# A change to a kernel

A Trainium2 kernel in raw Bass. Each change is traced through the code before it is run; then its result is given, and at the end why.

## The inputs

From the reference program:

~~~python
D_MODEL = 2048
BATCH = 1
SEQ = 256
DEPTH = 2
N_A_LAYERS = DEPTH // 2
N_B_LAYERS = DEPTH - N_A_LAYERS
CONV_WIDTH = 31
CONV_DIM = D_MODEL
HEAD_DIM = 128
N_HEADS = D_MODEL // HEAD_DIM
ATTN_DIM = N_HEADS * HEAD_DIM
DILATED_GROUPS = ((128, 1), (512, 4), (2048, 16))
N_GROUPS = len(DILATED_GROUPS)
BLOCK = 128
N_BUCKETS = 32
MAX_EXACT = N_BUCKETS // 2
MAX_DISTANCE = 2048
EPS = 1e-6
kernel_name = "yoco_conformer_dilated_hybrid"
_drawn_inputs = setup_inputs
def setup_inputs(seed: int = 0) -> dict:
    key = jax.random.key(seed)
    ks = jax.random.split(key, 16)
    f32 = jnp.float32
    D, E = D_MODEL, CONV_DIM
    nrm = lambda k, shape, scale: jax.random.normal(k, shape, f32) * scale
    return {
        "x": nrm(ks[0], (BATCH, SEQ, D), 1.0),
        "a_norm": 1.0 + nrm(ks[1], (N_A_LAYERS, D), 0.02),
        "a_w_in": nrm(ks[2], (N_A_LAYERS, D, 3 * E), D ** -0.5),
        "a_conv_w": nrm(ks[3], (N_A_LAYERS, CONV_WIDTH, E), CONV_WIDTH ** -0.5),
        "a_conv_b": nrm(ks[4], (N_A_LAYERS, E), 0.02),
        "a_ln_g": 1.0 + nrm(ks[5], (N_A_LAYERS, E), 0.02),
        "a_ln_b": nrm(ks[6], (N_A_LAYERS, E), 0.02),
        "a_w_out": nrm(ks[7], (N_A_LAYERS, E, D), E ** -0.5),
        "kv_norm": 1.0 + nrm(ks[8], (D,), 0.02),
        "w_kv": nrm(ks[9], (D, 2 * N_GROUPS * ATTN_DIM), D ** -0.5),
        "b_norm": 1.0 + nrm(ks[10], (N_B_LAYERS, D), 0.02),
        "b_w_in": nrm(ks[11], (N_B_LAYERS, D, (N_GROUPS + 1) * ATTN_DIM), D ** -0.5),
        "b_w_out": nrm(ks[12], (N_B_LAYERS, ATTN_DIM, D), ATTN_DIM ** -0.5),
        "rel_bias": nrm(ks[13], (N_BUCKETS, N_HEADS), 0.2),
        "final_norm": 1.0 + nrm(ks[14], (D,), 0.02),
    }
def setup_inputs(seed=0):
    import zlib
    import numpy as np
    out = dict(_drawn_inputs(seed))
    spreads = {}
    factors = {'a_norm': 5.271,
     'a_conv_b': 3.67,
     'a_ln_g': 6.616,
     'a_ln_b': 7.917,
     'kv_norm': 8.0,
     'b_norm': 8.0,
     'rel_bias': 3.376,
     'final_norm': 2.785}
    for name, (base, spread) in spreads.items():
        noise = np.random.default_rng([zlib.crc32(name.encode()), seed]).standard_normal(out[name].shape)
        drawn = base * np.exp(spread * noise) if base else spread * noise
        out[name] = __import__('jax').numpy.asarray(drawn.astype(out[name].dtype))
    for name, factor in factors.items():
        out[name] = (out[name] * factor).astype(out[name].dtype)
    return out
~~~

## The kernel

This version passes the check below. Parts that the changes do not touch are left out, as marked.

~~~python
import math
from contextlib import ExitStack
import concourse.bass as bass
from concourse import mybir
import numpy as np
F32 = mybir.dt.float32
F32R = mybir.dt.float32r
ALU = mybir.AluOpType
ACT = mybir.ActivationFunctionType
AX = mybir.AxisListType
P = 128
S = 256
D = 2048
KT = D // P
TT = S // P
HEADS = D // P
GROUPS = ((128, 1), (512, 4), (2048, 16))
NG = len(GROUPS)
TAPS = 31
BUCKETS = 32
MAX_DISTANCE = 2048
EPS = 1e-6
MASKED = -1e30
SCALE = float(P) ** -0.5
SLAB = 2048
HALF = SLAB // 2
CHUNK = 512
CHUNKS = D // CHUNK
RKT = 4
BIAS_W = 2 * S
A_NORM, KV_NORM, B_NORM, CONV_B, LN_G, LN_B = range(6)
VECTORS = 6
TAP_BLOCKS, TAP_REST = divmod(TAPS * KT, P)
class Stream:
    def __init__(self, base, count, per_turn, ring, half_ring, lo_base):
        self.base, self.count, self.per_turn = base, count, per_turn
        self.ring, self.half_ring, self.lo_base = ring, half_ring, lo_base
    def slot(self, j):
        return RAW_SLOTS - self.ring + j % self.ring
    def half_slot(self, half):
        return HALF_SLOTS - self.half_ring + half % self.half_ring
    def slabs_before(self, turn):
        return self.base + turn * self.per_turn
    def mm_halves(self, turn, half):
        return 2 * self.base + turn * (2 * self.per_turn) + (half + 1)
    def lo_halves(self, turn, half):
        return self.lo_base + turn * (2 * self.per_turn) + (half + 1)
    def last_half(self, j):
        return 2 * j + 1
    def half_before(self, turn, half):
        return half - self.half_ring
class HeadStream(Stream):
    def half_slot(self, half):
        return 0 if half == 2 * V_FIRST else super().half_slot(half)
    def half_before(self, turn, half):
        return half - self.half_ring * (2 if half == 2 * self.per_turn - 1 else 1)
    def last_half(self, j):
        j, before = j % self.per_turn, j // self.per_turn
        return (2 * j + 1 if j < V_FIRST else v_half(j - V_FIRST, 1)) + 2 * self.per_turn * before
class LastStream(Stream):
    def half_slot(self, half):
        return half % self.half_ring
    def half_before(self, turn, half):
        return half - self.half_ring if turn or half >= NG else -self.half_ring
RAW_SLOTS, HALF_SLOTS = 5, 6
U_RING = 4
PAIR_TAPS = 26
SEEDED_FROM = 2
ACC_BANKS = (4, 5, 7)
MEAN_SLAB, SQUARE_SLOT, VAR_SLAB, STD_SLOT = 8, 10, 11, 13
SPREAD = 8
OUT_SPLIT = 1216
TILE = 2 * (S + SPREAD)
Y_LOOP_SLABS = (4, 11, 14)
Z_SLAB = 2 * NG
V_FIRST = 2 * NG + 1
PART = KT * S
AB = Stream(0, 2 * KT, 4, 4, 4, 0)
ZS = Stream(AB.base + AB.count, KT, 4, 4, 4, AB.lo_base + 2 * AB.count)
A_OUT = Stream(ZS.base + ZS.count, CHUNKS * KT // RKT, KT // RKT, 4, 4, ZS.lo_base + 2 * ZS.count)
QKV = HeadStream(A_OUT.base + A_OUT.count, HEADS * (3 * NG + 1), 3 * NG + 1, 5, 5, 0)
B_OUT = LastStream(QKV.base + QKV.count, A_OUT.count, A_OUT.per_turn, 4, 4, A_OUT.lo_base + 2 * A_OUT.count)
def v_half(g, part):
    return 2 * V_FIRST + part * NG + g
def fills(stream, slot):
    n = 0
    for s in (AB, ZS, A_OUT, QKV, B_OUT):
        if s is stream:
            return n
        if slot >= RAW_SLOTS - s.ring:
            n += s.count // s.ring
def positive(eng, sem, value):
    if not isinstance(value, int) or value > 0:
        eng.wait_ge(sem, value)
def build(nc, x, a_norm, a_w_in, a_conv_w, a_conv_b, a_ln_g, a_ln_b, a_w_out, kv_norm, w_kv, b_norm,
          b_w_in, b_w_out, rel_bias, final_norm, bucket_rows, out):
    ctx = ExitStack()
    with ctx:
        def sb(name, shape, dt=F32):
            return ctx.enter_context(nc.sbuf_tensor(name, shape, dt))
        def shared(*tensors):
            with ExitStack() as early:
                return [early.enter_context(nc.sbuf_tensor(n, s, d)) for n, s, d in tensors]
        def sem(name):
            return ctx.enter_context(nc.semaphore(name))
# ... lines 106 to 123 left out
        (mem_y,) = shared(("mem_y", [P, 2 * PART], F32R))
        xn, u, b_sig, odd_taps, ch_sum, ln_std = shared(
            ("xn", [P, TT, D], F32), ("u", [P, U_RING, TAPS - 1 + S], F32), ("b_sig", [P, 2, S], F32),
            ("odd_taps", [P, S], F32), ("ch_sum", [P, 4, S], F32), ("ln_std", [P, S], F32))
        rows = y2[:, :, :].rearrange("p (t k) s -> p t (k s)", t=TT)
        squares = xn[:, :, :].rearrange("p t (b k s) -> p (t b) k s", b=2, s=S)
        q_t = sb("q_t", [P, NG, S])
        k_t = sb("k_t", [P, NG, S])
        r_row = sb("r_row", [P, S])
        rk_row = sb("rk_row", [P, S])
        v_rows = sb("v_rows", [P, TT, NG * P])
        prob = sb("prob", [P, NG * 3 * P])
        prob_t = sb("prob_t", [P, NG, 3 * P])
        bias = sb("bias", [P, NG, S])
        z_t = sb("z_t", [P, S])
        z_tanh = sb("z_tanh", [P, S])
        z_gate = sb("z_gate", [P, S])
        diag = prob[:, 0:TT * P].rearrange("p (t k) -> p t k", t=TT)
        anti = prob[:, TT * P:2 * TT * P].rearrange("p (t k) -> p t k", t=TT)
        def act_a(kt, part):
            first = kt * TILE + part * (S + SPREAD)
            return mem_a[:, first:first + S]
        def act_b(kt, part):
            first = kt * TILE + part * (S + SPREAD)
            return mem_b[:, first:first + S]
        def y_in(kt, part):
            first = part * PART + kt * S
            return mem_y[:, first:first + S]
        def y2_in(kt, part):
            first = part * PART + kt * S
            return mem_b[:, first:first + S]
        bank = [ctx.enter_context(nc.psum_tensor(f"bank{i}", [P, 512], F32)) for i in range(8)]
# ... lines 156 to 161 left out
        bias_dram = nc.dram_tensor("bias_dram", [HEADS, NG * BIAS_W], F32, kind="Internal")
        resid_dram = nc.dram_tensor("resid_dram", [P, TT, D], F32, kind="Internal")
# ... lines 164 to 178 left out
        q_copied, kz_copied = sem("q_copied"), sem("kz_copied")
# ... lines 180 to 189 left out
        x1_added, x1_squared, x1_summed, resid_stored = (
            sem("x1_added"), sem("x1_squared"), sem("x1_summed"), sem("resid_stored"))
        x1_std, x1_rstd, x1_turned = sem("x1_std"), sem("x1_rstd"), sem("x1_turned")
        kv_hi, kv_lo, qb_hi, qb_lo = sem("kv_hi"), sem("kv_lo"), sem("qb_hi"), sem("qb_lo")
        bias_loaded, bias_added, max_ready, exp_done = (
            sem("bias_loaded"), sem("bias_added"), sem("max_ready"), sem("exp_done"))
        scores_done, v_copied = sem("scores_done"), sem("v_copied")
        z_tanh_ready, z_gate_ready = sem("z_tanh_ready"), sem("z_gate_ready")
        row_maxed, rden_ready, prob_ready, prob_turned, prob_copied = (
            sem("row_maxed"), sem("rden_ready"), sem("prob_ready"), sem("prob_turned"), sem("prob_copied"))
        attended, y2_ready, y2_hi, y2_lo = sem("attended"), sem("y2_ready"), sem("y2_hi"), sem("y2_lo")
        resid_in, gain_in = sem("resid_in"), sem("gain_in")
        x2_added, x2_squared, x2_summed, x2_std, x2_rstd = (
# ... lines 203 to 216 left out
        v_scale = stat[:, 26:28]
        mean_sq = stat[:, 28:30]
        def vector(which, kt):
            return vectors[:, which, kt:kt + 1]
        def load_slab(sp, stream, turn, j, src):
            slot = stream.slot(j)
            if isinstance(turn, int) and turn == 0 and j < stream.ring:
                before = {id(AB): None, id(ZS): AB, id(A_OUT): ZS, id(QKV): A_OUT, id(B_OUT): QKV}[id(stream)]
                if before is not None:
                    last = before.last_half(before.count + j - stream.ring) + 1
                    sp.wait_ge(lo_dve if before is QKV else lo_pool, before.lo_base + last)
            else:
                sp.wait_ge(lo_dve if stream is QKV else lo_pool,
                           stream.lo_halves(turn, stream.last_half(j - stream.ring)))
            sp.dma_start(raw[:, slot, :], src).then_inc(raw_in[slot], 16)
        def split_hi(act, stream, turn, j, halves=(0, 1)):
            slot = stream.slot(j)
            loads = fills(stream, slot) + j // stream.ring + 1
            for half in (2 * j + n for n in halves):
                part = (half % 2) * HALF
                if half % 2 == 0:
                    act.wait_ge(raw_in[slot], 16 * (turn * (stream.per_turn // stream.ring) + loads))
                positive(act, mm_done, stream.mm_halves(turn, stream.half_before(turn, half)))
                nc.scalar.activation(w_hi[:, stream.half_slot(half), :], raw[:, slot, part:part + HALF],
                                     ACT.Copy).then_inc(hi_done, 1)
        def split_lo(eng, stream, turn, j, done, halves=(0, 1)):
            slot = stream.slot(j)
            for half in (2 * j + n for n in halves):
                part = (half % 2) * HALF
                eng.wait_ge(hi_done, stream.mm_halves(turn, half))
                eng.tensor_tensor(w_lo[:, stream.half_slot(half), :], raw[:, slot, part:part + HALF],
                                  w_hi[:, stream.half_slot(half), :].bitcast(F32),
                                  ALU.subtract).then_inc(done, 1)
        def split_hi_v(act, h, g, part):
            slot, half = QKV.slot(V_FIRST + g), v_half(g, part)
            if part == 0:
                act.wait_ge(raw_in[slot], 16 * (h * (QKV.per_turn // QKV.ring) + fills(QKV, slot)
                                                + (V_FIRST + g) // QKV.ring + 1))
            act.wait_ge(mm_done, QKV.mm_halves(h, QKV.half_before(h, half)))
            nc.scalar.activation(w_hi[:, QKV.half_slot(half), :], raw[:, slot, part * HALF:(part + 1) * HALF],
                                 ACT.Copy).then_inc(hi_done, 1)
        def split_lo_v(dve, h, g, part):
            slot, half = QKV.slot(V_FIRST + g), v_half(g, part)
            dve.wait_ge(hi_done, QKV.mm_halves(h, half))
            nc.vector.tensor_tensor(w_lo[:, QKV.half_slot(half), :], raw[:, slot, part * HALF:(part + 1) * HALF],
                                    w_hi[:, QKV.half_slot(half), :].bitcast(F32), ALU.subtract).then_inc(lo_dve, 1)
        def project_v(pe, h, part):
            first = QKV.half_slot(v_half(0, part))
            pe.wait_ge(lo_dve, QKV.lo_halves(h, v_half(NG - 1, part)))
            for k in range(KT // 2):
                kt = part * (KT // 2) + k
                v_hi = w_hi[:, first:first + NG, k * P:(k + 1) * P]
                v_lo = w_lo[:, first:first + NG, k * P:(k + 1) * P]
                for t in range(TT):
                    x_h, x_l = (act_a(kt, n)[:, t * P:(t + 1) * P] for n in (0, 1))
                    dst = bank[5 + t][:, 0:NG * P].rearrange("p (g d) -> p g d", g=NG)
                    nc.tensor.matmul(dst, x_h, v_hi, start=(kt == 0), stop=False)
                    nc.tensor.matmul(dst, x_h, v_lo, start=False, stop=False)
                    mm = nc.tensor.matmul(dst, x_l, v_hi, start=False, stop=(kt == KT - 1))
            mm.then_inc(mm_done, NG)
        def project(pe, stream, turn, j, dst, source, source_ready=None):
            for half in (2 * j, 2 * j + 1):
                project_tiles(pe, stream, turn, half, range(KT // 2), dst, source, source_ready).then_inc(mm_done, 1)
        def project_tiles(pe, stream, turn, half, tiles, dst, source, source_ready=None, piece_ready=None):
# ... lines 281 to 312 left out
        def turned(kt):
            return bank[4 + 2 * (kt // RKT % 2) + kt % RKT // 2][:, (kt % 2) * S:(kt % 2 + 1) * S]
        def acc_of(c, k):
            return bank[ACC_BANKS[c % 3]][:, (k % 2) * S:(k % 2 + 1) * S]
        def taps_before(c):
            return sum(TAPS + 1 if n < SEEDED_FROM else TAPS - 1 for n in range(c))
# ... lines 319 to 340 left out
        def out_slab(w, c, q):
            return w.rearrange("(kt p) n -> p kt n", p=P)[:, q * RKT:(q + 1) * RKT, c * CHUNK:(c + 1) * CHUNK]
        def head_slab(j, first_col):
            if j < NG:
                return kv_cols[:, :, bass.ds(first_col + 2 * j * D, P)]
            if j < V_FIRST:
                return q_cols[:, :, bass.ds(first_col + (j - NG) * D, P)]
            return kv_cols[:, :, bass.ds(first_col + (2 * (j - V_FIRST) + 1) * D, P)]
# ... lines 349 to 384 left out
            def load_bias(first):
                src = bass.AP(bias_dram, first, [[1, P], [BIAS_W, NG], [1, S]])
                sp.dma_start(bias[:, :, :], src).then_inc(bias_loaded, 16)
# ... lines 388 to 453 left out
        def _(act):
# ... lines 455 to 486 left out
            def gate_b(turn, n):
                act.wait_ge(mm_done, AB.mm_halves(turn, 4 * n + 3))
                positive(act, u_ready, 2 * turn + n - 1)
                nc.scalar.activation(b_sig[:, n, :], bank[2 * n + 1][:, 0:S], ACT.Sigmoid).then_inc(b_gated, 1)
            def gate_z(c):
                if c == 0:
                    act.wait_ge(vec_stored, 16)
                act.wait_ge(mm_done, ZS.mm_halves(c // 4, 2 * (c % 4) + 1))
                nc.scalar.activation(gate[:, c, :], bank[c % 4][:, 0:S], ACT.Silu).then_inc(gate_ready, 1)
            def seed_taps(c):
                act.wait_ge(u_ready, c + 1)
                act.wait_ge(taps_ready, 1)
                positive(act, tap_done, taps_before(c - 2))
                for k in range(2):
                    acc, tap = acc_of(c, k), taps[:, k, c:c + 1]
                    src = u[:, c % U_RING, k:k + S]
                    if k == 0:
                        nc.scalar.activation(acc, src, ACT.Identity, bias=vector(CONV_B, c),
                                             scale=tap).then_inc(seeded, 1)
                    else:
                        nc.scalar.activation(acc, src, ACT.Copy, scale=tap).then_inc(seeded, 1)
# ... lines 508 to 531 left out
            for kt in range(KT + 1):
# ... lines 533 to 539 left out
                if kt > 0:
                    act.wait_ge(y_ready, kt)
                    nc.scalar.activation(y_in(kt - 1, 0), y_stage[(kt - 1) % 3], ACT.Copy).then_inc(y_hi, 1)
                if kt in Y_LOOP_SLABS:
                    j = Y_LOOP_SLABS.index(kt)
                    split_hi(act, A_OUT, 0, j)
                    gate_z(KT - 3 + j)
            def square_rows(c, t):
                cols = slice(c * CHUNK, (c + 1) * CHUNK)
                act.wait_ge(x1_added, TT * c + t + 1)
                positive(act, x1_squared, TT * c + t)
                nc.scalar.activation(sq_scrap[:, :], x_sb[:, t, cols], ACT.Square,
                                     accum_out=sq_part[:, t, c:c + 1]).then_inc(x1_squared, 1)
            def input_hi(c):
                act.wait_ge(x1_turned, c + 1)
                for kt in range(RKT * c, RKT * (c + 1)):
                    nc.scalar.activation(act_a(kt, 0)[:, ::-1], turned(kt), ACT.Copy,
                                         scale=vector(KV_NORM, kt)).then_inc(kv_hi, 1)
                for kt in range(RKT * c, RKT * (c + 1)):
                    act.wait_ge(kv_lo, 2 * (kt // 2 + 1))
                    nc.scalar.activation(act_b(kt, 0), turned(kt), ACT.Copy,
                                         scale=vector(B_NORM, kt)).then_inc(qb_hi, 1)
            for n in range(3, A_OUT.count):
                c, q = divmod(n, A_OUT.per_turn)
# ... lines 564 to 577 left out
            for t in range(TT):
                act.wait_ge(x1_summed, t + 1)
                nc.scalar.activation(std[:, t:t + 1], sq_sum[:, t:t + 1], ACT.Sqrt, bias=eps,
                                     scale=1.0 / D).then_inc(x1_std, 1)
            input_hi(CHUNKS - 1)
            def copy_q(h, j):
                act.wait_ge(mm_done, QKV.mm_halves(h, 2 * j + 1))
                nc.scalar.activation(q_t[:, j - NG, :], bank[j % 2][:, 0:S], ACT.Copy).then_inc(q_copied, 1)
            def tanh_gate(h):
                act.wait_ge(kz_copied, (h + 1) * (NG + 1))
                nc.scalar.activation(z_tanh[:, :], z_t[:, :], ACT.Tanh, scale=0.5).then_inc(z_tanh_ready, 1)
            def copy_v(h):
                act.wait_ge(mm_done, QKV.mm_halves(h, v_half(NG - 1, 1)))
                for t in range(TT):
                    nc.scalar.activation(v_rows[:, t, :], bank[5 + t][:, 0:NG * P], ACT.Copy,
                                         scale=v_scale[:, t:t + 1]).then_inc(v_copied, 1)
            def exps(h):
                act.wait_ge(max_ready, h + 1)
                nc.scalar.activation(prob[:, 0:NG * P], prob[:, 0:NG * P], ACT.Exp, bias=neg_max[:, 0:1],
                                     accum_out=den[:, 0:1]).then_inc(exp_done, 1)
                nc.scalar.activation(prob[:, NG * P:], prob[:, NG * P:], ACT.Exp, bias=neg_max[:, 1:2],
                                     accum_out=den[:, 1:2]).then_inc(exp_done, 1)
            def copy_probs(h):
                act.wait_ge(prob_turned, h + 1)
                for g in range(NG):
                    nc.scalar.activation(prob_t[:, g, :], bank[2 + g][:, 0:3 * P], ACT.Copy).then_inc(prob_copied, 1)
            def split_vs(h):
                for part in range(2):
                    for g in range(NG):
                        split_hi_v(act, h, g, part)
                    if part == 0:
                        copy_q(h, 2 * NG - 1)
            for j in range(2, V_FIRST):
                split_hi(act, QKV, 0, j)
                if NG <= j - 2:
                    copy_q(0, j - 2)
                if j == 4:
                    act.wait_ge(table_set, 3)
                    nc.scalar.activation(scrap, eps, ACT.Exp).then_inc(table_set, 1)
            split_vs(0)
            act.wait_ge(v_scale_ready, 1)
            with act.Fori(1, HEADS) as h:
                for j in range(V_FIRST):
# ... lines 621 to 624 left out
                        copy_v(h - 1)
                        tanh_gate(h - 1)
                    if j == 2:
                        copy_probs(h - 1)
                    if NG <= j - 2:
                        copy_q(h, j - 2)
                split_vs(h)
            last = HEADS - 1
            def y2_his(tiles):
                for kt in tiles:
                    nc.scalar.activation(y2_in(kt, 0), y2[:, kt, :], ACT.Copy).then_inc(y2_hi, 1)
            split_hi(act, B_OUT, 0, 0)
            split_hi(act, B_OUT, 0, 1, halves=(0,))
            act.wait_ge(y2_ready, last)
            tanh_gate(last)
            y2_his(range(KT // 2))
# ... lines 641 to 648 left out
            act.wait_ge(y2_ready, HEADS)
            nc.scalar.activation(y2_in(last, 0), y2[:, last, :], ACT.Copy).then_inc(y2_hi, 1)
            def square_out(c, t):
                act.wait_ge(x2_added, TT * c + t + 1)
                if c > 0:
                    act.wait_ge(x2_squared, TT * (c - 1) + t + 1)
                nc.scalar.activation(bank[4 + t][:, :], resid[:, t, c * CHUNK:(c + 1) * CHUNK], ACT.Square,
                                     accum_out=sq_part[:, t, c:c + 1]).then_inc(x2_squared, 1)
# ... lines 657 to 666 left out
            for t in range(TT):
                square_out(CHUNKS - 1, t)
                act.wait_ge(x2_summed, t + 1)
                nc.scalar.activation(std[:, t:t + 1], sq_sum[:, t:t + 1], ACT.Sqrt, bias=eps,
                                     scale=1.0 / D).then_inc(x2_std, 1)
                act.wait_ge(x2_rstd, t + 1)
                act.wait_ge(gained, TT * (CHUNKS - 1) + t + 1)
# ... lines 674 to 678 left out
        def _(dve):
# ... lines 680 to 682 left out
            def scale_rows(t, std_sem, rstd_sem, normed_sem):
                dve.wait_ge(std_sem, t + 1)
                nc.vector.reciprocal(rstd[:, t:t + 1], std[:, t:t + 1]).then_inc(rstd_sem, 1)
                dve.wait_ge(rstd_sem, t + 1)
                for cols in (slice(0, D // 2), slice(D // 2, D)):
                    nc.vector.tensor_scalar(xn[:, t, cols], x_sb[:, t, cols], rstd[:, t:t + 1], None,
                                            ALU.mult).then_inc(normed_sem, 1)
# ... lines 690 to 733 left out
            def taps_up_to(end):
                for n in range(done_taps[0], end):
                    c, k = n // TAPS, n % TAPS
                    tap(c, k)
                    if k == TAPS - 1 and c % 4 == 3:
                        q = c // 4
                        dve.wait_ge(tap_done, taps_before(c + 1))
                        nc.vector.tensor_reduce(ch_sum[:, q, :], conv[:, 4 * q:4 * q + 4, :].rearrange("p k s -> p s k"),
                                                AX.X, ALU.add).then_inc(ch_summed, 1)
                done_taps[0] = end
            def glu(c):
                dve.wait_ge(b_gated, c + 1)
                if c >= U_RING:
                    dve.wait_ge(tap_done, taps_before(c - U_RING + 1))
                nc.vector.tensor_tensor(u[:, c % U_RING, TAPS - 1:], bank[2 * (c % 2)][:, 0:S], b_sig[:, c % 2, :],
                                        ALU.mult).then_inc(u_ready, 1)
            def copy_vec(g):
                dve.wait_ge(vec_made, g + 1)
                nc.vector.tensor_copy(bias_vec[:, g * BIAS_W:(g + 1) * BIAS_W], bank[6 + g % 2][0:HEADS, :]
                                      ).then_inc(vec_copied, 1)
# ... lines 754 to 792 left out
            def wait_chunk(stream, c, t, first_done):
                if c == CHUNKS - 1 and t == 0:
                    dve.wait_ge(first_done, 1)
                else:
                    dve.wait_ge(mm_done, stream.mm_halves(c, 2 * stream.per_turn - 1))
            def sum_squares(t, squared_sem, summed_sem):
                dve.wait_ge(squared_sem, TT * (CHUNKS - 1) + t + 1)
                nc.vector.tensor_reduce(sq_sum[:, t:t + 1], sq_part[:, t, :], AX.X, ALU.add).then_inc(summed_sem, 1)
            def add_layer0(c, t):
                wait_chunk(A_OUT, c, t, a_first_done)
                cols = x_sb[:, t, c * CHUNK:(c + 1) * CHUNK]
                nc.vector.tensor_tensor(cols, bank[2 * (c % 2) + t][:, :], cols, ALU.add).then_inc(x1_added, 1)
            def input_lo(c):
                for kt in range(RKT * c, RKT * (c + 1)):
                    dve.wait_ge(kv_hi, 2 * (kt // 2 + 1))
                    nc.vector.scalar_tensor_tensor(
                        out=act_a(kt, 1)[:, ::-1], in0=turned(kt), scalar=vector(KV_NORM, kt),
                        in1=act_a(kt, 0)[:, ::-1].bitcast(F32), op0=ALU.mult, op1=ALU.subtract).then_inc(kv_lo, 1)
                for kt in range(RKT * c, RKT * (c + 1)):
                    dve.wait_ge(qb_hi, 2 * (kt // 2 + 1))
                    nc.vector.scalar_tensor_tensor(
                        out=act_b(kt, 1), in0=turned(kt), scalar=vector(B_NORM, kt),
                        in1=act_b(kt, 0).bitcast(F32), op0=ALU.mult, op1=ALU.subtract).then_inc(qb_lo, 1)
            for c in range(CHUNKS - 1):
                for t in range(TT):
# ... lines 818 to 830 left out
            for t in range(TT):
                nc.vector.tensor_scalar(diag[:, t, :], ident[:, :], rstd[:, t:t + 1], None,
                                        ALU.mult).then_inc(diag_ready, 1)
                nc.vector.tensor_scalar(anti[:, t, ::-1], ident[:, :], rstd[:, t:t + 1], None,
                                        ALU.mult).then_inc(diag_ready, 1)
            nc.vector.tensor_scalar(q_scale, rstd, SCALE, None, ALU.mult).then_inc(r_rows_copied, 1)
            dve.wait_ge(r_rows_made, 1)
            nc.vector.tensor_scalar(r_row[:, :], bank[2][:, 0:S], float(D), None, ALU.mult).then_inc(r_rows_copied, 1)
            nc.vector.tensor_scalar(rk_row[:, ::-1], bank[2][:, 0:S], float(D), None,
                                    ALU.mult).then_inc(r_rows_copied, 1)
            dve.wait_ge(r_rows_made, 2)
            nc.vector.tensor_scalar(v_scale, bank[3][:, 0:TT], float(D), None, ALU.mult).then_inc(v_scale_ready, 1)
            input_lo(CHUNKS - 1)
            dve.wait_ge(r_rows_copied, 3)
            def scale_head(h, j):
                dst, row = (k_t[:, j, :], rk_row) if j < NG else (z_t[:, :], r_row)
                dve.wait_ge(mm_done, QKV.mm_halves(h, 2 * j + 1))
                if j == Z_SLAB:
                    dve.wait_ge(z_gate_ready, h + 1)
                nc.vector.tensor_tensor(dst, bank[j % 2][:, 0:S], row[:, :], ALU.mult).then_inc(kz_copied, 1)
            def biased_scores(h):
                dve.wait_ge(scores_done, h + 1)
                dve.wait_ge(bias_loaded, 16 * (h + 1))
                nc.vector.scalar_tensor_tensor(
                    out=prob[:, 0:NG * P].rearrange("p (g k) -> p g k", g=NG),
                    in0=bank[2][:, 0:NG * P].rearrange("p (g k) -> p g k", g=NG), scalar=q_scale[:, 0:1],
                    in1=bias[:, :, 0:P], op0=ALU.mult, op1=ALU.add).then_inc(bias_added, 1)
                nc.vector.scalar_tensor_tensor(
                    out=prob[:, NG * P:NG * P + 2 * S].rearrange("p (g k) -> p g k", g=2),
                    in0=bank[3][:, 0:2 * S].rearrange("p (g k) -> p g k", g=2), scalar=q_scale[:, 1:2],
                    in1=bias[:, 0:2, :], op0=ALU.mult, op1=ALU.add).then_inc(bias_added, 1)
                nc.vector.scalar_tensor_tensor(
                    out=prob[:, NG * P + 2 * S:], in0=bank[4][:, 0:S], scalar=q_scale[:, 1:2],
                    in1=bias[:, 2, :], op0=ALU.mult, op1=ALU.add).then_inc(bias_added, 1)
                for t, cols in enumerate((prob[:, 0:NG * P], prob[:, NG * P:])):
                    dve.wait_ge(bias_added, 3 * h + (1 if t == 0 else 3))
                    nc.vector.tensor_reduce(row_max[:, t:t + 1], cols, AX.X, ALU.max).then_inc(row_maxed, 1)
                dve.wait_ge(row_maxed, 2 * (h + 1))
                nc.vector.tensor_scalar(neg_max, row_max, -1.0, None, ALU.mult).then_inc(max_ready, 1)
            def normalise(h):
                dve.wait_ge(exp_done, 2 * (h + 1))
                nc.vector.reciprocal(rden, den).then_inc(rden_ready, 1)
                dve.wait_ge(rden_ready, h + 1)
                for t, cols in enumerate((prob[:, 0:NG * P], prob[:, NG * P:])):
                    nc.vector.tensor_scalar(cols, cols, rden[:, t:t + 1], None, ALU.mult).then_inc(prob_ready, 1)
            def gated(h, dst):
                dve.wait_ge(z_tanh_ready, h + 1)
                nc.vector.scalar_tensor_tensor(out=z_gate[:, :], in0=z_tanh[:, :], scalar=1.0, in1=z_t[:, :],
                                               op0=ALU.add, op1=ALU.mult).then_inc(z_gate_ready, 1)
                dve.wait_ge(z_gate_ready, h + 2)
                dve.wait_ge(attended, h + 1)
                nc.vector.scalar_tensor_tensor(out=dst, in0=bank[7][:, 0:S], scalar=0.5, in1=z_gate[:, :],
                                               op0=ALU.mult, op1=ALU.mult).then_inc(y2_ready, 1)
            def split_vs(h):
                for part in range(2):
                    for g in range(NG):
                        split_lo_v(dve, h, g, part)
                        if (g, part) == (0, 1):
                            scale_head(h, Z_SLAB)
            for j in range(2, V_FIRST):
                split_lo(dve, QKV, 0, j, lo_dve)
                if j - 2 < NG:
                    scale_head(0, j - 2)
            split_vs(0)
            with dve.Fori(1, HEADS) as h:
                head_before = dve.snap(h - 1)
                for j in range(V_FIRST):
                    split_lo(dve, QKV, h, j, lo_dve)
                    if 0 <= j - 2 < NG:
                        scale_head(h, j - 2)
                    if j == 0:
                        biased_scores(h - 1)
                        normalise(h - 1)
                    if j == 5:
                        dve.wait_ge(resid_stored, 16)
                        gated(h - 1, y2[:, bass.ds(head_before, 1), :].rearrange("p a s -> p (a s)"))
                split_vs(h)
            last = HEADS - 1
            def y2_los(tiles):
                for kt in tiles:
                    dve.wait_ge(y2_hi, kt + 1)
                    nc.vector.tensor_tensor(y2_in(kt, 1), y2[:, kt, :], y2_in(kt, 0).bitcast(F32),
                                            ALU.subtract).then_inc(y2_lo, 1)
            biased_scores(last)
            y2_los(range(KT // 2))
            normalise(last)
            y2_los(range(KT // 2, last))
            gated(last, y2[:, last, :])
            dve.wait_ge(y2_hi, HEADS)
            nc.vector.tensor_tensor(y2_in(last, 1), y2[:, last, :], y2_in(last, 0).bitcast(F32),
                                    ALU.subtract).then_inc(y2_lo, 1)
            def add_layer1(c, t):
                wait_chunk(B_OUT, c, t, b_first_done)
                cols = resid[:, t, c * CHUNK:(c + 1) * CHUNK]
                nc.vector.tensor_tensor(cols, bank[2 * (c % 2) + t][:, :], cols, ALU.add).then_inc(x2_added, 1)
            def gain_columns(c, t):
                cols = slice(c * CHUNK, (c + 1) * CHUNK)
                dve.wait_ge(x2_added, TT * c + t + 1)
                nc.vector.tensor_tensor(rows[:, t, cols], resid[:, t, cols], gain_row[:, cols],
                                        ALU.mult).then_inc(gained, 1)
            def rstd_out(t):
                dve.wait_ge(x2_std, t + 1)
                nc.vector.reciprocal(rstd[:, t:t + 1], std[:, t:t + 1]).then_inc(x2_rstd, 1)
                dve.wait_ge(x2_rstd, t + 1)
            def scale_out(t):
                cols = rows[:, t, 0:OUT_SPLIT]
                nc.vector.tensor_scalar(cols, cols, rstd[:, t:t + 1], None, ALU.mult).then_inc(out_ready, 1)
            dve.wait_ge(resid_in, 16)
            dve.wait_ge(gain_in, 16)
# ... lines 940 to 958 left out
        def _(pe):
            pe.wait_ge(consts, 3)
            def turn_rows(t, normed, turned):
                for kt in range(KT):
                    if kt % (KT // 2) == 0:
                        pe.wait_ge(normed, 2 * t + kt // (KT // 2) + 1)
                    if (t, kt) == (0, KT // 2):
                        pe.wait_ge(rows_in, VECTORS * 16)
                        nc.tensor.transpose(turned_vectors, vector_rows[:, :],
                                            ident[0:VECTORS * KT, 0:VECTORS * KT]).then_inc(rows_turned, 1)
                    if (t, kt) == (0, KT - 2):
                        pe.wait_ge(param_ready, 1)
                    nc.tensor.transpose(bank[kt // 2][:, (kt % 2) * S + t * P:(kt % 2) * S + (t + 1) * P],
                                        xn[:, t, kt * P:(kt + 1) * P], ident[:, :]).then_inc(turned, 1)
# ... lines 973 to 1003 left out
            for n in range(KT):
# ... lines 1005 to 1009 left out
                if n == MEAN_SLAB:
                    pe.wait_ge(vec_copied, NG)
                    for q in range(4):
                        pe.wait_ge(ch_summed, q + 1)
                        mm = nc.tensor.matmul(bank[6][:, 0:S], mean_w[:, :], ch_sum[:, q, :], start=(q == 0), stop=(q == 3))
                    mm.then_inc(mean_ready, 1)
                if n == VAR_SLAB:
                    for q in range(4):
                        pe.wait_ge(sq_summed, q + 1)
                        mm = nc.tensor.matmul(bank[7][:, 0:S], mean_w[:, :], ch_sum[:, q, :], start=(q == 0), stop=(q == 3))
                    mm.then_inc(var_ready, 1)
            def turn_x1(c):
                pe.wait_ge(x1_added, TT * (c + 1))
                positive(pe, qb_lo, RKT * (c - 1))
                for kt in range(RKT * c, RKT * (c + 1)):
                    for t in range(TT):
                        mm = nc.tensor.transpose(turned(kt)[:, t * P:(t + 1) * P], x_sb[:, t, kt * P:(kt + 1) * P],
                                                 ident[:, :])
                mm.then_inc(x1_turned, 1)
            for c in range(CHUNKS):
                if c < 2:
# ... lines 1031 to 1045 left out
            for t in range(TT):
                mm = nc.tensor.matmul(bank[2][:, t * P:(t + 1) * P], mean_w[:, :], diag[:, t, :], start=True, stop=True)
            mm.then_inc(r_rows_made, 1)
            for t in range(TT):
                mm = nc.tensor.matmul(bank[3][:, t:t + 1], anti[:, TT - 1 - t, :], mean_w[:, 0:1], start=True, stop=True)
            mm.then_inc(r_rows_made, 1)
            project_tiles(pe, QKV, 0, 2, range(KT // 2), bank[1], act_a)
            project_tiles(pe, QKV, 0, 1, range(before_last - KT // 2, KT // 2), bank[0], act_a, kv_lo).then_inc(mm_done, 2)
            project_tiles(pe, QKV, 0, 3, range(KT // 2), bank[1], act_a).then_inc(mm_done, 1)
            def scores(h):
                pe.wait_ge(kz_copied, h * (NG + 1) + NG)
                pe.wait_ge(q_copied, (h + 1) * NG)
                for g in range(NG):
                    nc.tensor.matmul(bank[2][:, g * P:(g + 1) * P], q_t[:, g, 0:P], k_t[:, g, P:2 * P],
                                     start=True, stop=True)
                for g in range(NG):
                    dst = bank[3][:, g * S:(g + 1) * S] if g < 2 else bank[4][:, 0:S]
                    mm = nc.tensor.matmul(dst, q_t[:, g, P:2 * P], k_t[:, g, :], start=True, stop=True)
                mm.then_inc(scores_done, 1)
            def turn_probs(h):
                pe.wait_ge(prob_ready, 2 * (h + 1))
                for g in range(NG):
                    late = NG * P + g * S
                    for n, col in enumerate((g * P, late + P, late)):
                        mm = nc.tensor.transpose(bank[2 + g][:, n * P:(n + 1) * P], prob[:, col:col + P], ident[:, :])
                mm.then_inc(prob_turned, 1)
            def attend(h):
                pe.wait_ge(prob_copied, NG * (h + 1))
                pe.wait_ge(v_copied, TT * (h + 1))
                for g in range(NG):
                    nc.tensor.matmul(bank[7][:, 0:S], v_rows[:, 1, g * P:(g + 1) * P], prob_t[:, g, 0:S],
                                     start=(g == 0), stop=False)
                for g in range(NG):
                    mm = nc.tensor.matmul(bank[7][:, P:S], v_rows[:, 0, g * P:(g + 1) * P], prob_t[:, g, S:S + P],
                                          start=False, stop=(g == NG - 1))
                mm.then_inc(attended, 1)
            def head_slab_product(h, j, ready=None):
                if j == 0:
                    pe.wait_ge(kz_copied, h * (NG + 1))
                elif j == 1:
                    pe.wait_ge(q_copied, h * NG)
                elif j - 2 < NG:
                    pe.wait_ge(kz_copied, h * (NG + 1) + (j - 1))
                else:
                    pe.wait_ge(q_copied, h * NG + (j - 1 - NG))
                project(pe, QKV, h, j, bank[j % 2], act_a if j < NG else act_b, ready)
            def head_values_and_scores(h):
                project_v(pe, h, 0)
                scores(h)
                project_v(pe, h, 1)
            for j in range(2, V_FIRST):
# ... lines 1097 to 1107 left out
            for c in range(CHUNKS):
                if c >= 2:
                    pe.wait_ge(x2_added, TT * (c - 1))
                if c == 1:
                    pe.wait_ge(prob_copied, NG * HEADS)
                if c == 0:
                    pe.wait_ge(kz_copied, HEADS * (NG + 1))
                for q in range(B_OUT.per_turn - (c == CHUNKS - 1)):
                    out_project(pe, B_OUT, c, q, bank[2 * (c % 2):2 * (c % 2) + 2], y2_in, y2_lo if c == 0 else None)
# ... lines 1117 to 1121 left out
INPUTS = ["x", "a_norm", "a_w_in", "a_conv_w", "a_conv_b", "a_ln_g", "a_ln_b", "a_w_out", "kv_norm", "w_kv",
# ... lines 1123 to 1137 left out
def kernel(**inputs):
    import concourse.bacc as bacc
    from concourse.bass_utils import run_bass_kernel_spmd
    nc = bacc.Bacc("TRN2", target_bir_lowering=False, num_devices=1)
    arrays = {name: np.ascontiguousarray(inputs[name]) for name in INPUTS}
    arrays["bucket_rows"] = bucket_table()
    args = [nc.dram_tensor(f"{n}_dram", a.shape, mybir.dt.from_np(a.dtype), kind="ExternalInput").ap()
            for n, a in arrays.items()]
    out = nc.dram_tensor("out_dram", (1, S, D), F32, kind="ExternalOutput").ap()
    build(nc, *args, out)
    done = run_bass_kernel_spmd(nc, [{f"{n}_dram": a for n, a in arrays.items()}], core_ids=[0])
    return done.results[0]["out_dram"]
~~~

## The check

Each version is built for the chip and then run in the instruction-level simulator with its race detector on. The run must end, and the outputs must be finite and agree with the reference within bounds. A version can fail by a data race, a semaphore race, a deadlock, NaN or inf, wrong values, a read of memory that it has not written, or a refusal by the build. The simulator fills memory that was never written with NaN and refuses most reads of bytes that still belong to an earlier tile.

## Change 1, to the kernel above

~~~diff
--- before.py
+++ after.py
@@ -127,17 +127,22 @@
             ("odd_taps", [P, S], F32), ("ch_sum", [P, 4, S], F32), ("ln_std", [P, S], F32))
         rows = y2[:, :, :].rearrange("p (t k) s -> p t (k s)", t=TT)
         squares = xn[:, :, :].rearrange("p t (b k s) -> p (t b) k s", b=2, s=S)
-        q_t = sb("q_t", [P, NG, S])
+        q_t = sb("q_t", [P, NG, P])
+        q_hi, q_lo = sb("q_hi", [P, NG, P], F32R), sb("q_lo", [P, NG, P], F32R)
         k_t = sb("k_t", [P, NG, S])
+        k_hi, k_lo = sb("k_hi", [P, NG, S], F32R), sb("k_lo", [P, NG, S], F32R)
         r_row = sb("r_row", [P, S])
         rk_row = sb("rk_row", [P, S])
-        v_rows = sb("v_rows", [P, TT, NG * P])
+        v_rows = sb("v_rows", [P, NG * P])
+        v_hi, v_lo = sb("v_hi", [P, NG * P], F32R), sb("v_lo", [P, NG * P], F32R)
+        (prob_hi,) = shared(("prob_hi", [P, NG, S], F32R))
         prob = sb("prob", [P, NG * 3 * P])
-        prob_t = sb("prob_t", [P, NG, 3 * P])
+        prob_t = sb("prob_t", [P, NG, P])
+        prob_lo = sb("prob_lo", [P, NG, S], F32R)
         bias = sb("bias", [P, NG, S])
         z_t = sb("z_t", [P, S])
         z_tanh = sb("z_tanh", [P, S])
-        z_gate = sb("z_gate", [P, S])
+        z_gate = z_tanh
         diag = prob[:, 0:TT * P].rearrange("p (t k) -> p t k", t=TT)
         anti = prob[:, TT * P:2 * TT * P].rearrange("p (t k) -> p t k", t=TT)
         def act_a(kt, part):
@@ -193,6 +198,8 @@
         kv_hi, kv_lo, qb_hi, qb_lo = sem("kv_hi"), sem("kv_lo"), sem("qb_hi"), sem("qb_lo")
         bias_loaded, bias_added, max_ready, exp_done = (
             sem("bias_loaded"), sem("bias_added"), sem("max_ready"), sem("exp_done"))
+        k_his, k_split, q_his, q_split = sem("k_his"), sem("k_split"), sem("q_his"), sem("q_split")
+        v_his, v_split, prob_his, prob_split = sem("v_his"), sem("v_split"), sem("prob_his"), sem("prob_split")
         scores_done, v_copied = sem("scores_done"), sem("v_copied")
         z_tanh_ready, z_gate_ready = sem("z_tanh_ready"), sem("z_gate_ready")
         row_maxed, rden_ready, prob_ready, prob_turned, prob_copied = (
@@ -582,15 +589,20 @@
             input_hi(CHUNKS - 1)
             def copy_q(h, j):
                 act.wait_ge(mm_done, QKV.mm_halves(h, 2 * j + 1))
-                nc.scalar.activation(q_t[:, j - NG, :], bank[j % 2][:, 0:S], ACT.Copy).then_inc(q_copied, 1)
+                nc.scalar.activation(q_hi[:, j - NG, :], bank[j % 2][:, P:S], ACT.Copy).then_inc(q_his, 1)
+                nc.scalar.activation(q_t[:, j - NG, :], bank[j % 2][:, 0:P], ACT.Copy).then_inc(q_copied, 1)
+            def keys_hi(h, g):
+                act.wait_ge(kz_copied, h * (NG + 1) + g + 1)
+                nc.scalar.activation(k_hi[:, g, :], k_t[:, g, :], ACT.Copy).then_inc(k_his, 1)
             def tanh_gate(h):
                 act.wait_ge(kz_copied, (h + 1) * (NG + 1))
                 nc.scalar.activation(z_tanh[:, :], z_t[:, :], ACT.Tanh, scale=0.5).then_inc(z_tanh_ready, 1)
             def copy_v(h):
                 act.wait_ge(mm_done, QKV.mm_halves(h, v_half(NG - 1, 1)))
-                for t in range(TT):
-                    nc.scalar.activation(v_rows[:, t, :], bank[5 + t][:, 0:NG * P], ACT.Copy,
-                                         scale=v_scale[:, t:t + 1]).then_inc(v_copied, 1)
+                nc.scalar.activation(v_hi[:, :], bank[6][:, 0:NG * P], ACT.Copy,
+                                     scale=v_scale[:, 1:2]).then_inc(v_his, 1)
+                nc.scalar.activation(v_rows[:, :], bank[5][:, 0:NG * P], ACT.Copy,
+                                     scale=v_scale[:, 0:1]).then_inc(v_copied, 1)
             def exps(h):
                 act.wait_ge(max_ready, h + 1)
                 nc.scalar.activation(prob[:, 0:NG * P], prob[:, 0:NG * P], ACT.Exp, bias=neg_max[:, 0:1],
@@ -600,17 +612,21 @@
             def copy_probs(h):
                 act.wait_ge(prob_turned, h + 1)
                 for g in range(NG):
-                    nc.scalar.activation(prob_t[:, g, :], bank[2 + g][:, 0:3 * P], ACT.Copy).then_inc(prob_copied, 1)
+                    nc.scalar.activation(prob_hi[:, g, :], bank[2 + g][:, 0:S], ACT.Copy).then_inc(prob_his, 1)
+                for g in range(NG):
+                    nc.scalar.activation(prob_t[:, g, :], bank[2 + g][:, S:3 * P], ACT.Copy).then_inc(prob_copied, 1)
             def split_vs(h):
                 for part in range(2):
                     for g in range(NG):
                         split_hi_v(act, h, g, part)
                     if part == 0:
                         copy_q(h, 2 * NG - 1)
+                        keys_hi(h, NG - 1)
             for j in range(2, V_FIRST):
                 split_hi(act, QKV, 0, j)
                 if NG <= j - 2:
                     copy_q(0, j - 2)
+                    keys_hi(0, j - 2 - NG)
                 if j == 4:
                     act.wait_ge(table_set, 3)
                     nc.scalar.activation(scrap, eps, ACT.Exp).then_inc(table_set, 1)
@@ -628,6 +644,7 @@
                         copy_probs(h - 1)
                     if NG <= j - 2:
                         copy_q(h, j - 2)
+                        keys_hi(h, j - 2 - NG)
                 split_vs(h)
             last = HEADS - 1
             def y2_his(tiles):
@@ -848,6 +865,23 @@
                 if j == Z_SLAB:
                     dve.wait_ge(z_gate_ready, h + 1)
                 nc.vector.tensor_tensor(dst, bank[j % 2][:, 0:S], row[:, :], ALU.mult).then_inc(kz_copied, 1)
+            def head_lo(h, g):
+                dve.wait_ge(q_his, h * NG + g + 1)
+                nc.vector.tensor_tensor(q_lo[:, g, :], bank[(NG + g) % 2][:, P:S], q_hi[:, g, :].bitcast(F32),
+                                        ALU.subtract).then_inc(q_split, 1)
+                dve.wait_ge(k_his, h * NG + g + 1)
+                nc.vector.tensor_tensor(k_lo[:, g, :], k_t[:, g, :], k_hi[:, g, :].bitcast(F32),
+                                        ALU.subtract).then_inc(k_split, 1)
+            def values_lo(h):
+                dve.wait_ge(v_his, h + 1)
+                nc.vector.scalar_tensor_tensor(out=v_lo[:, :], in0=bank[6][:, 0:NG * P], scalar=v_scale[:, 1:2],
+                                               in1=v_hi[:, :].bitcast(F32), op0=ALU.mult,
+                                               op1=ALU.subtract).then_inc(v_split, 1)
+            def probs_lo(h):
+                for g in range(NG):
+                    dve.wait_ge(prob_his, h * NG + g + 1)
+                    nc.vector.tensor_tensor(prob_lo[:, g, :], bank[2 + g][:, 0:S], prob_hi[:, g, :].bitcast(F32),
+                                            ALU.subtract).then_inc(prob_split, 1)
             def biased_scores(h):
                 dve.wait_ge(scores_done, h + 1)
                 dve.wait_ge(bias_loaded, 16 * (h + 1))
@@ -885,12 +919,16 @@
                 for part in range(2):
                     for g in range(NG):
                         split_lo_v(dve, h, g, part)
+                        if (g, part) == (NG - 1, 0):
+                            head_lo(h, NG - 1)
                         if (g, part) == (0, 1):
                             scale_head(h, Z_SLAB)
             for j in range(2, V_FIRST):
                 split_lo(dve, QKV, 0, j, lo_dve)
                 if j - 2 < NG:
                     scale_head(0, j - 2)
+                else:
+                    head_lo(0, j - 2 - NG)
             split_vs(0)
             with dve.Fori(1, HEADS) as h:
                 head_before = dve.snap(h - 1)
@@ -898,9 +936,15 @@
                     split_lo(dve, QKV, h, j, lo_dve)
                     if 0 <= j - 2 < NG:
                         scale_head(h, j - 2)
+                    elif j >= 2:
+                        head_lo(h, j - 2 - NG)
                     if j == 0:
                         biased_scores(h - 1)
                         normalise(h - 1)
+                    if j == 1:
+                        values_lo(h - 1)
+                    if j == 2:
+                        probs_lo(h - 1)
                     if j == 5:
                         dve.wait_ge(resid_stored, 16)
                         gated(h - 1, y2[:, bass.ds(head_before, 1), :].rearrange("p a s -> p (a s)"))
@@ -915,6 +959,8 @@
             y2_los(range(KT // 2))
             normalise(last)
             y2_los(range(KT // 2, last))
+            values_lo(last)
+            probs_lo(last)
             gated(last, y2[:, last, :])
             dve.wait_ge(y2_hi, HEADS)
             nc.vector.tensor_tensor(y2_in(last, 1), y2[:, last, :], y2_in(last, 0).bitcast(F32),
@@ -1055,12 +1101,16 @@
             def scores(h):
                 pe.wait_ge(kz_copied, h * (NG + 1) + NG)
                 pe.wait_ge(q_copied, (h + 1) * NG)
+                pe.wait_ge(k_split, (h + 1) * NG)
+                pe.wait_ge(q_split, (h + 1) * NG)
                 for g in range(NG):
-                    nc.tensor.matmul(bank[2][:, g * P:(g + 1) * P], q_t[:, g, 0:P], k_t[:, g, P:2 * P],
+                    nc.tensor.matmul(bank[2][:, g * P:(g + 1) * P], q_t[:, g, :], k_t[:, g, P:2 * P],
                                      start=True, stop=True)
                 for g in range(NG):
                     dst = bank[3][:, g * S:(g + 1) * S] if g < 2 else bank[4][:, 0:S]
-                    mm = nc.tensor.matmul(dst, q_t[:, g, P:2 * P], k_t[:, g, :], start=True, stop=True)
+                    nc.tensor.matmul(dst, q_hi[:, g, :], k_hi[:, g, :], start=True, stop=False)
+                    nc.tensor.matmul(dst, q_hi[:, g, :], k_lo[:, g, :], start=False, stop=False)
+                    mm = nc.tensor.matmul(dst, q_lo[:, g, :], k_hi[:, g, :], start=False, stop=True)
                 mm.then_inc(scores_done, 1)
             def turn_probs(h):
                 pe.wait_ge(prob_ready, 2 * (h + 1))
@@ -1071,12 +1121,16 @@
                 mm.then_inc(prob_turned, 1)
             def attend(h):
                 pe.wait_ge(prob_copied, NG * (h + 1))
-                pe.wait_ge(v_copied, TT * (h + 1))
+                pe.wait_ge(prob_split, NG * (h + 1))
+                pe.wait_ge(v_copied, h + 1)
+                pe.wait_ge(v_split, h + 1)
                 for g in range(NG):
-                    nc.tensor.matmul(bank[7][:, 0:S], v_rows[:, 1, g * P:(g + 1) * P], prob_t[:, g, 0:S],
-                                     start=(g == 0), stop=False)
+                    v_h, v_l = (v[:, g * P:(g + 1) * P] for v in (v_hi, v_lo))
+                    nc.tensor.matmul(bank[7][:, 0:S], v_h, prob_hi[:, g, :], start=(g == 0), stop=False)
+                    nc.tensor.matmul(bank[7][:, 0:S], v_h, prob_lo[:, g, :], start=False, stop=False)
+                    nc.tensor.matmul(bank[7][:, 0:S], v_l, prob_hi[:, g, :], start=False, stop=False)
                 for g in range(NG):
-                    mm = nc.tensor.matmul(bank[7][:, P:S], v_rows[:, 0, g * P:(g + 1) * P], prob_t[:, g, S:S + P],
+                    mm = nc.tensor.matmul(bank[7][:, P:S], v_rows[:, g * P:(g + 1) * P], prob_t[:, g, :],
                                           start=False, stop=(g == NG - 1))
                 mm.then_inc(attended, 1)
             def head_slab_product(h, j, ready=None):
~~~

### Trace

1. The hunks in diff order.
 - Allocations: `q_t` becomes [P,3,128]. `q_hi`/`q_lo` [P,3,128], `k_hi`/`k_lo` [P,3,256] and `v_hi`/`v_lo` [P,384] are new. `v_rows` becomes [P,384] and `prob_t` [P,3,128]. `prob_lo` is new, `prob_hi` overlays `prob`, and `z_gate` becomes `z_tanh`.
 - Semaphores: `k_his`, `k_split`, `q_his`, `q_split`, `v_his`, `v_split`, `prob_his`, `prob_split`.
 - Scalar engine: `copy_q` makes two reads of `bank[j % 2]`; `keys_hi` is new; `copy_v` reads bank 6 then 5; `copy_probs` reads banks 2 to 4 twice.
 - Vector engine: `head_lo`, `values_lo` and `probs_lo`, with their call sites in the prologue, the loop and the tail.
 - Tensor engine: waits and three-product matmuls in `scores` and `attend`.

2. Space and overlay. `mem_y` (8192 floats) and the `xn` group are freed by `shared`, so `q_t` starts at the same base.
 - The later group was 6656 floats. It is now q 1152, k 2304, rows 512, v 1152, prob 1152, prob_t 384, prob_lo 768, bias 768, z 512 = 8704 floats.
 - The peak rises from 8192 to 8704 floats, 2 KiB. The whole total cannot be formed, since lines 106 to 123 are left out.
 - `bias` moves to floats 7424 to 8191, still inside `mem_y`. The wait of the first `load_bias` is left out and stays open.

3. Does `prob_hi` over `prob` destroy live data? `copy_probs` writes it after `act.wait_ge(prob_turned, h + 1)`, when the transposes have read `prob`. The next write of `prob` is `biased_scores(h)` in trip h+1. It comes after `gated(h-1)` in trip h, which holds `dve.wait_ge(attended, h + 1)` (called with h-1). The readers have finished, so this closes.

4. `z_gate = z_tanh`. The first operation of `gated` runs in place over the same range, element by element. The next `tanh_gate` waits `kz_copied >= (h+1)*(NG+1)`, whose last increment is `scale_head(h, Z_SLAB)`, after both operations of `gated(h-1)` on the vector queue. The Trainium skill calls that queue strict FIFO, and a next operation starts only when the pipe empties unless it is not held. The existing reuse of bank 7 rests on the same sort of order. No failure is followed from here.

5. Values. Old `v_rows[:, 1]` came from bank 6 and met `prob_t[:, g, 0:S]`; now `v_hi`/`v_lo` from bank 6 meet `prob_hi`/`prob_lo` of `bank[2+g][:, 0:S]`. Bank 5 meets columns S to 3P. `q_hi` takes queries P:S and meets all keys. The three products hi·hi, hi·lo, lo·hi are the scheme of `project_v`. In bank 3 the g=0 group ends before g=1 issues its `start=True`, so no open sum loses its bits. In bank 7 only g=0 starts. The arithmetic holds.

6. Deadlock on `q_split`? In `scores(0)` the tensor engine needs `k_split >= 3` and `q_split >= 3`.
 - The prologue gives `head_lo(0,0)` at j=5 and `head_lo(0,1)` at j=6. `split_vs(0)` gives `head_lo(0,2)` after its part-0 splits.
 - That last one needs `q_his` 3 and `k_his` 3, from `copy_q(0,5)` and `keys_hi(0,2)` after the scalar engine's part-0 splits. Those need only slab 5's products, `kz_copied >= 3` and older halves.
 - `scores` comes after `project_v(pe, h, 0)`, so no cycle appears. For the last head, counts reach 48, matching `(h+1)*NG` with h=15.

7. Who guards the PSUM bank that `head_lo` now reads? For g=0 it reads `bank[(NG + g) % 2][:, P:S]` = bank 1, holding slab 3. The next product into bank 1 is slab 5.
 - Its guard in `head_slab_product` is `pe.wait_ge(q_copied, h * NG + (j - 1 - NG))`, so in head 0 `q_copied >= 1`. That increment comes from the scalar engine's `q_t` copy of slab 3. `q_split` is awaited only in `scores`.

8. Does another wait order it? The product of slab 5 needs slab 5's split parts. The body of `project_tiles` is partly left out, so its exact wait is unseen; the natural one is `lo_dve`.
 - The vector queue at j=5 runs `split_lo(dve, QKV, 0, 5, lo_dve)` and then `head_lo(0, 0)`. Both `lo_dve` increments of slab 5 come before the bank 1 read.
 - The scalar queue at j=5 runs `split_hi` for slab 5, then `copy_q(0, 3)`: `q_his` becomes 1, then `q_copied` 1, then `keys_hi(0, 0)`.
 - The vector read is released by `q_his` = 1 and the tensor write by `q_copied` = 1, one short copy later. Nothing printed makes the write wait for `q_split` = 1.

9. Could the read still always come first? If the vector engine is still in `split_lo` of slab 5's second half when `q_copied` arrives, the tensor engine can begin slab 5's first half. Its first matmul overwrites bank 1, and `q_lo` would subtract `q_hi` of slab 3 from slab 5's sums. Even with a prompt vector engine the two accesses are unordered.

10. The other slabs. g=1 reads bank 0 (slab 4) and slab 6 writes bank 0 after `q_copied >= 2`, while `head_lo(h,1)` follows `split_lo` of slab 6: the same hole. g=2 reads bank 1 (slab 5); the next bank 1 writer is slab 1 of head h+1, whose `lo_dve` comes after `head_lo(h,2)` in the vector queue, so that one closes. In loop trips, for example h=7, slab 5 waits `q_copied >= 22` and `head_lo(7,0)` waits `q_his >= 22`, the same pair.

11. Read against read. `q_his` fires after the first copy, and the scalar engine then reads `bank[j % 2][:, 0:P]` while `head_lo` reads columns P:S of the same bank. The Trainium skill on PSUM says two engines on one bank and quadrant collide, reads against reads included. `input_lo` avoids this with `kv_hi, 2 * (kt // 2 + 1)`; `head_lo` has no like wait. `probs_lo` can meet the second reads of `copy_probs` likewise.

12. Remaining reuse. Banks 2 to 4 are rewritten by `scores(h)`, after `k_split` of head h, later than `probs_lo(h-1)`. Bank 6 is rewritten after `lo_dve` of values, later than `values_lo(h-1)`. `k_t` is rewritten after `k_his` was awaited in `head_lo`. These close.

13. Ranking: the unordered bank 1 read by `head_lo(0,0)` against slab 5's matmul comes first and exists in every head. The shared-bank reads stand beside it. Wrong values would be a consequence, and space stays a lesser risk. The expected result is a reported race on PSUM.

Verdict before the run: it fails with a data race (chance of passing: 6 in 100).

### Result

The version failed with a data race.

~~~text
PsumBankConflict: PSUM bank conflict (core 0): DVE READ(bank1) and the earlier Activation READ(bank1) both use PSUM bank 1, partitions 0-31, and nothing orders them: the earlier instruction is Activation instruction #314 and engine DVE is only synchronized with Activation instructions through #313.
Prior Instruction I-1256 : ACT Activation out=[dt.float32@q_t_set:[[384, 128], [1, 128]]] in=[dt.float32@bank1_set:[[512, 128], [1, 128]], 0, 1, 0] func=ActivationFunctionType.Copy  update:S[q_copied]++1
Current Instruction I-2913 : DVE TensorTensor wait:S[q_his]>=1 out=[dt.float32r@q_lo_set:[[384, 128], [1, 128]]] in=[dt.float32@bank1_set+128:[[512, 128], [1, 128]], dt.float32@q_hi_set:[[384, 128], [1, 128]]] op=AluOpType.subtract  update:S[q_split]++1
~~~

## Trying a fix

Step 11 found it: #313 is the `q_hi` copy behind `q_his`, #314 the `q_t` copy I-1256, and I-2913 is `head_lo(0, 0)`. The repair must order all shared reads, `probs_lo` included, and guard the overwrites of steps 7 and 10 with `q_split`.

~~~diff
--- before.py
+++ after.py
@@ -590,6 +590,6 @@
             def copy_q(h, j):
                 act.wait_ge(mm_done, QKV.mm_halves(h, 2 * j + 1))
+                nc.scalar.activation(q_t[:, j - NG, :], bank[j % 2][:, 0:P], ACT.Copy).then_inc(q_copied, 1)
                 nc.scalar.activation(q_hi[:, j - NG, :], bank[j % 2][:, P:S], ACT.Copy).then_inc(q_his, 1)
-                nc.scalar.activation(q_t[:, j - NG, :], bank[j % 2][:, 0:P], ACT.Copy).then_inc(q_copied, 1)
             def keys_hi(h, g):
                 act.wait_ge(kz_copied, h * (NG + 1) + g + 1)
@@ -613,7 +613,7 @@
                 act.wait_ge(prob_turned, h + 1)
                 for g in range(NG):
+                    nc.scalar.activation(prob_t[:, g, :], bank[2 + g][:, S:3 * P], ACT.Copy).then_inc(prob_copied, 1)
+                for g in range(NG):
                     nc.scalar.activation(prob_hi[:, g, :], bank[2 + g][:, 0:S], ACT.Copy).then_inc(prob_his, 1)
-                for g in range(NG):
-                    nc.scalar.activation(prob_t[:, g, :], bank[2 + g][:, S:3 * P], ACT.Copy).then_inc(prob_copied, 1)
             def split_vs(h):
                 for part in range(2):
@@ -1138,9 +1138,9 @@
                     pe.wait_ge(kz_copied, h * (NG + 1))
                 elif j == 1:
-                    pe.wait_ge(q_copied, h * NG)
+                    pe.wait_ge(q_split, h * NG)
                 elif j - 2 < NG:
                     pe.wait_ge(kz_copied, h * (NG + 1) + (j - 1))
                 else:
-                    pe.wait_ge(q_copied, h * NG + (j - 1 - NG))
+                    pe.wait_ge(q_split, h * NG + (j - 1 - NG))
                 project(pe, QKV, h, j, bank[j % 2], act_a if j < NG else act_b, ready)
             def head_values_and_scores(h):
~~~

With the copies reversed, `q_his` and `prob_his` follow the scalar engine's last read of each bank. `q_split` then follows both engines' reads, so slabs 5 and 6, and slab 1 of the next head, cannot overwrite early. The counts match and no space is added. The new waits form no cycle in the printed order. The left-out bias load and loop lines remain the main risk; a pass is likely. Chance of passing: 80 in 100.

The patched version passed the check.

The pass shows that the reported reads are now ordered and that the simulator finds no further fault behind them; the patched version was not run on a chip. The patch cures the fault and keeps the change's three-product scheme. It gives up one overlap: `probs_lo` cannot start until all three `prob_t` copies are done. No hunk was run alone, so the `j == 1` wait is not proven needed. The printed code shows no other place to mend.

## Why change 1 failed

The PSUM page of the Trainium skill decides the case: two engines may not use one bank and quadrant at once, reads included, and disjoint columns do not help. A semaphore raised by the first of two copies says nothing of the second, so it alone cannot release another engine's read of that bank and quadrant, unless the second copy is itself ordered after that read.

The first kernel read each query product with a single scalar copy and no vector read, so it had no such pair.

A chip would be harmed whenever the two reads overlap: the PSUM page measured scalar against vector reads raising `PSUM_COLLISION` and returning wrong data. That is not run for this kernel.

The trace in hindsight. The forecast before the first run was right. Step 11 decided it: both reads, the same bank, and "reads against reads included". Step 13 is false in its ranking: "against slab 5's matmul comes first". The reported pair is the two reads, vector against scalar. The recounts in steps 2, 6, 7 and 10 hold: 8704 floats, 48 at the last head, `q_copied >= 1` for slab 5, and 22 at h=7. The tensor-write hole of steps 7 to 10 is sound by the printed waits, but no run shows it; the patched version closes it with `q_split`. Step 8, and the closure of g=2 in step 10, lean on a wait in the left-out part of `project_tiles`; the closure of bank 6 in step 12 rests on the `lo_dve` wait printed in `project_v`. The first result does not settle step 2's open `load_bias` doubt; the patched version's pass found no fault there in the simulator.

To carry over. When a change splits one PSUM copy into two and gives a second engine a read of that bank, order that read against every copy that shares a 32-partition quadrant with it, even if its columns are disjoint; a wait for the last of the copies is one way. Then order the bank's next writer after the new reader too.
